# A change to a kernel

A Trainium2 kernel in Tile. Each change is traced through the code before it is run; then its result is given, and at the end why.

## The inputs

From the reference program:

~~~python
D_MODEL = 1024
BATCH = 1
SEQ = 1024
DEPTH = 1
GDN_HEADS = 8
GDN_DK = 128
GDN_DV = 128
GDN_CONV = 4
GDN_CHUNK = 64
MLA_HEADS = 8
MLA_Q_RANK = 384
MLA_KV_RANK = 256
MLA_NOPE = 128
MLA_ROPE = 64
MLA_V = 128
ROPE_THETA = 10000.0
Q_BLOCK = 128
D_FF = 2816
FFN_CONV = 3
EPS = 1e-6
SPLIT_SIZES = (
    3 * GDN_HEADS * GDN_DK if GDN_DK == GDN_DV else 2 * GDN_HEADS * GDN_DK + GDN_HEADS * GDN_DV,
    GDN_HEADS * GDN_DV,
    GDN_HEADS,
    GDN_HEADS,
    MLA_Q_RANK,
    MLA_KV_RANK,
    MLA_ROPE,
    D_MODEL,
    D_MODEL,
)
D_IN = sum(SPLIT_SIZES)
kernel_name = "hybrid_gdn_mla_convffn_block"
_drawn_inputs = setup_inputs
def setup_inputs(seed: int = 0) -> dict:
    key = jax.random.key(seed)
    ks = jax.random.split(key, 24)
    L, D = DEPTH, D_MODEL
    nrm = lambda k, shape, fan: jax.random.normal(k, shape, jnp.float32) * (fan ** -0.5)
    gain = lambda k, n: 1.0 + 0.05 * jax.random.normal(k, (L, n), jnp.float32)
    a_log = jnp.log(jax.random.uniform(ks[3], (L, GDN_HEADS), jnp.float32, 1.0, 16.0))
    dt = jnp.exp(jax.random.uniform(ks[4], (L, GDN_HEADS), jnp.float32, math.log(1e-3), math.log(1e-1)))
    dt_bias = dt + jnp.log(-jnp.expm1(-dt))
    return {
        "x": jax.random.normal(ks[0], (BATCH, SEQ, D), jnp.float32),
        "norm_mix_g": gain(ks[1], D),
        "w_in": nrm(ks[2], (L, D, D_IN), D),
        "conv_qkv_w": nrm(ks[5], (L, GDN_CONV, SPLIT_SIZES[0]), GDN_CONV),
        "gdn_a_log": a_log,
        "gdn_dt_bias": dt_bias,
        "gdn_norm_g": gain(ks[6], GDN_DV),
        "mla_q_norm_g": gain(ks[7], MLA_Q_RANK),
        "w_uq": nrm(ks[8], (L, MLA_Q_RANK, MLA_HEADS * (MLA_NOPE + MLA_ROPE)), MLA_Q_RANK),
        "mla_kv_norm_g": gain(ks[9], MLA_KV_RANK),
        "w_ukv": nrm(ks[10], (L, MLA_KV_RANK, MLA_HEADS * (MLA_NOPE + MLA_V)), MLA_KV_RANK),
        "w_o_gdn": nrm(ks[11], (L, GDN_HEADS * GDN_DV, D), GDN_HEADS * GDN_DV),
        "w_o_mla": nrm(ks[12], (L, MLA_HEADS * MLA_V, D), MLA_HEADS * MLA_V),
        "w_out": nrm(ks[13], (L, D, D), D),
        "norm_ffn_g": gain(ks[14], D),
        "w_up": nrm(ks[15], (L, D, 2 * D_FF), D),
        "conv_ffn_w": nrm(ks[16], (L, FFN_CONV, 2 * D_FF), FFN_CONV),
        "w_down": nrm(ks[17], (L, D_FF, D), D_FF),
        "norm_final_g": 1.0 + 0.05 * jax.random.normal(ks[18], (D,), jnp.float32),
    }
def setup_inputs(seed=0):
    import zlib
    import numpy as np
    out = dict(_drawn_inputs(seed))
    spreads = {}
    factors = {'gdn_norm_g': 14.728, 'mla_q_norm_g': 8.0, 'mla_kv_norm_g': 8.0, 'norm_ffn_g': 5.809}
    for name, (base, spread) in spreads.items():
        noise = np.random.default_rng([zlib.crc32(name.encode()), seed]).standard_normal(out[name].shape)
        drawn = base * np.exp(spread * noise) if base else spread * noise
        out[name] = __import__('jax').numpy.asarray(drawn.astype(out[name].dtype))
    for name, factor in factors.items():
        out[name] = (out[name] * factor).astype(out[name].dtype)
    return out
~~~

## The kernel

This version passes the check below. Parts that the changes do not touch are left out, as marked.

~~~python
from contextlib import ExitStack
import numpy as np
import concourse.bass as bass
import concourse.tile as tile
from concourse import mybir
F32 = mybir.dt.float32
F32R = mybir.dt.float32r
BF16 = mybir.dt.bfloat16
AF = mybir.ActivationFunctionType
ALU = mybir.AluOpType
AX = mybir.AxisListType
PSUM = bass.MemoryType.PSUM
DRAM = bass.MemoryType.DRAM
P = 128
S = 1024
D = 1024
NS = S // P
KD = D // P
H = 8
QR, KVR, ROPE = 384, 256, 64
DFF = 2816
NF = DFF // P
EPS = 1e-6
SCALE = float(128 + ROPE) ** -0.5
BIG = 1e30
OFF_GATE = 3072
OFF_TOK = 4096
N_TOK0 = 400
N_TOK1 = 320
N_TOK = N_TOK0 + N_TOK1
OFF_GA = 4816
OFF_GB = 5840
N_C = QR + KVR + ROPE
BLK = 16
NB = P // BLK
# ... lines 36 to 58 left out
class GdnPools:
    EARLY = ("bt", "dt", "xx", "tt", "mb", "xb", "xtmp", "xc", "kq0", "ma0", "vhat0", "ktok0", "xt0")
    def __init__(self, early, late):
        self.early, self.late = early, late
    def tile(self, shape, dtype, name, **kw):
        return (self.early if name in self.EARLY else self.late).tile(shape, dtype, name=name, **kw)
def f(ap):
    return ap.bitcast(F32)
class Block:
    def __init__(self, ctx, tc, ins, out, dbg=None):
        self.ctx, self.tc, self.nc = ctx, tc, tc.nc
        self.i, self.out, self.dbg = ins, out, dbg
        self.const = self.pool(ctx, "const")
        self.dram = ctx.enter_context(tc.tile_pool(name="dram", bufs=1, space=DRAM))
        self.load_constants()
    def dump(self, name, ap):
        if self.dbg is not None and name in self.dbg:
            self.nc.sync.dma_start(out=self.dbg[name], in_=ap)
    def load_constants(self):
        nc, const = self.nc, self.const
        mats = const.tile([P, 7, P], F32, name="mats")
        nc.scalar.dma_start(out=mats[:, 0, :], in_=self.i["c_mats"][:, 0, :])
        self.ident, self.tri, self.strict, self.ones = (mats[:, n, :] for n in range(4))
        self.blk, self.lvl = mats[:, 4, :], {BLK: mats[:, 5, :], 2 * BLK: mats[:, 6, :]}
        self.mats = mats
        pw = const.tile([P, 2, NS], F32, name="pw")
        nc.vector.memset(pw[:, 0, :], -0.5)
        nc.vector.memset(pw[:, 1, :], 0.5)
        self.mhalf, self.phalf = pw[:, 0, :], pw[:, 1, :]
    def after(self, ins, prev):
        if prev is not None:
            self.tc.add_manual_dep(ins.ins, prev.ins.name,
                                   mybir.DependencyInfo(mybir.DependencyClass.NoSync, mybir.DependencyReason.DATA), reason="order")
        return ins
    def load_small(self, stage):
# ... lines 94 to 96 left out
        neg = stage.tile([P, 2, P], F32, name="neg")
        nc.sync.dma_start(out=neg, in_=i["c_mats"][:, 7:9, :])
        bfm = const.tile([P, 3, P], BF16, name="bfm")
# ... lines 100 to 102 left out
        eye = const.tile([NS * NB, BLK, BLK], F32, name="eye")
        nc.gpsimd.memset(eye, 0.0)
        for j in range(BLK):
            nc.gpsimd.memset(eye[:, j, j:j + 1], 1.0)
        self.eye_blk = eye
        rows = stage.tile([P, 3, P], F32, name="rows")
# ... lines 109 to 116 left out
        cols = const.tile([P, 3, P], F32, name="cols")
        ps = self.bank("sc", (P, 4, P))
        for n in range(3):
            nc.tensor.transpose(ps[:, n, :], rows[:, n, :], self.ident)
        nc.scalar.copy(out=cols, in_=ps[:, 0:3, :])
        self.cw = cols[:, 0, 0:96].rearrange("p (j n) -> p n j", j=4)
        self.g_c, self.g_gdn = cols[:, 0, 96:101], cols[:, 0, 101:102]
        self.cf = cols[:, 1:3, :].rearrange("p a b -> p (a b)")[:, :3 * 2 * NF].rearrange("p (j n) -> p n j", j=3)
        ad = const.tile([P, 2, H], F32, name="ad")
# ... lines 126 to 128 left out
    def pool(self, c, name, bufs=1, **kw):
        return c.enter_context(self.tc.tile_pool(name=name, bufs=bufs, reuse_waits="tile", **kw))
    def phase(self, c, name, weights, banks):
        self.wp, self.wt = self.pool(c, name), weights
        self.banks = {t: (self.pool(c, f"{name}_{t}", n, space=PSUM), t) for t, n in banks}
    def wtile(self, tag, part, kt, n, dt=F32R):
        size, bufs = self.wt[tag]
        t = self.wp.tile([P, size], dt, name=tag + part, bufs=bufs)
        return t[:, :kt * n].rearrange("p (k n) -> p k n", k=kt)
    def bank(self, tag, shape=(P, 512)):
        pool, name = self.banks[tag]
        return pool.tile(list(shape), F32, name=name)
    def rope_tile(self, pool):
        rope = pool.tile([P, 2, NS, ROPE], F32, name="rope")
        self.rope_c, self.rope_s = rope[:, 0], rope[:, 1]
        return rope
    def load_w(self, src, kt, n, keep=None, tag="w"):
        nc = self.nc
        raw = self.wtile("raw", "", kt, n, F32)
        nc.sync.dma_start(out=raw, in_=src)
        if keep is None:
            hi, lo = self.wtile(tag, "hi", kt, n), self.wtile(tag, "lo", kt, n)
        else:
            hi, lo = keep
        nc.scalar.copy(out=hi, in_=raw)
        nc.vector.tensor_tensor(out=lo, in0=raw, in1=f(hi), op=ALU.subtract)
        return hi, lo
    def rows(self, w):
        return w.rearrange("(k p) n -> p k n", p=P)
    def rstd(self, pool, ss, n, name):
        nc = self.nc
        m = ss.shape[-1]
        ms = pool.tile([P, m], F32, name=name + "_ms")
        nc.vector.tensor_scalar(out=ms, in0=ss, scalar1=1.0 / n, scalar2=EPS, op0=ALU.mult, op1=ALU.add)
        r = pool.tile([P, m], F32, name=name + "_r")
        nc.gpsimd.tensor_tensor(out=r, in0=ms, in1=self.mhalf[:, :m], op=ALU.pow)
        return r
    def mm3(self, ps, l, r, first, last):
        nc = self.nc
        (lh, ll), (rh, rl) = l, r
        nc.tensor.matmul(ps, lhsT=ll, rhs=rh, start=first, stop=False)
        nc.tensor.matmul(ps, lhsT=lh, rhs=rh, start=False, stop=False)
        nc.tensor.matmul(ps, lhsT=lh, rhs=rl, start=False, stop=last)
    def proj(self, ps, w, rhs):
        nc = self.nc
        wh, wl = w
        halves = [(ps[:, n, :], slice(n * 512, (n + 1) * 512)) for n in range(2)]
        for k, (rh, rl) in enumerate(rhs):
            for o, c in halves:
                nc.tensor.matmul(o, lhsT=wl[:, k, :], rhs=rh[:, c], start=k == 0, stop=False)
            for o, c in halves:
                nc.tensor.matmul(o, lhsT=wh[:, k, :], rhs=rh[:, c], start=False, stop=False)
                nc.tensor.matmul(o, lhsT=wh[:, k, :], rhs=rl[:, c], start=False, stop=k == len(rhs) - 1)
    def norm_transpose(self, xt, gb, pool, hT, s, tag):
        nc = self.nc
        h = pool.tile([P, D], F32, name="h")
        ss = pool.tile([P, 1], F32, name="ss")
# ... lines 186 to 188 left out
        for half in range(2):
            ps = self.bank(tag, (P, 4, P))
            for k in range(4):
                kk = half * 4 + k
                nc.tensor.transpose(ps[:, k, :], h[:, kk * P:(kk + 1) * P], self.ident)
            hi = hT[0][:, half * 4:half * 4 + 4, s * P:(s + 1) * P]
            lo = hT[1][:, half * 4:half * 4 + 4, s * P:(s + 1) * P]
            nc.scalar.copy(out=hi, in_=ps)
            nc.vector.tensor_tensor(out=lo, in0=ps, in1=f(hi), op=ALU.subtract)
    def mix_in(self, hT):
        nc, tc, i = self.nc, self.tc, self.i
        with ExitStack() as c:
            p1 = self.pool(c, "p1", 2)
            p1c = self.pool(c, "p1c", 1)
            gb = p1c.tile([P, D], F32, name="gmix")
            whi = p1c.tile([P, KD, N_TOK], F32R, name="wt_hi")
            wlo = p1c.tile([P, KD, N_TOK], F32R, name="wt_lo")
            ab = p1c.tile([P, NS, 2 * H], F32, name="ab")
            cT = p1c.tile([P, 6, S], F32, name="cT")
            for s in range(NS):
                xt = p1.tile([P, D], F32, name="xt")
# ... lines 210 to 219 left out
            for s in range(NS):
# ... lines 221 to 230 left out
                cn = p1.tile([P, N_C], F32, name="cn")
                ss = p1.tile([P, 2], F32, name="ssc")
# ... lines 233 to 241 left out
                t2 = p1.tile([P, ROPE], F32, name="t2")
# ... lines 243 to 253 left out
                nc.scalar.activation(out=cT[:, 4, cs], in_=tb[:, 0, :], func=AF.Copy, scale=self.g_c[:, 4:5])
                nc.scalar.copy(out=cT[:ROPE, 5, cs], in_=tb[:ROPE, 1, :])
            for t in range(5):
                nc.gpsimd.dma_start(out=self.c_dram[t], in_=cT[:, t, :])
            nc.gpsimd.dma_start(out=self.kp_dram, in_=cT[:ROPE, 5, :])
            self.decays(p1c, ab)
    def decays(self, pool, ab):
# ... lines 261 to 263 left out
        t = lambda name: pool.tile(sh, F32, name=name)
# ... lines 265 to 284 left out
        na = pool.tile([P, H], F32, name="na")
        nc.scalar.activation(out=na, in_=self.a_log, func=AF.Exp)
        nc.vector.tensor_scalar(out=na, in0=na, scalar1=-1.0, scalar2=None, op0=ALU.mult)
        mk = lambda name: self.const.tile(sh, F32, name=name)
# ... lines 289 to 297 left out
    def gdn_conv(self, g, hT, col, out=None):
# ... lines 299 to 301 left out
        self.proj(ps, w, hT)
        src = ps.rearrange("p a b -> p (a b)")
        acc = g.tile([P, S], F32, name="acc", bufs=3)
        n = col // P
        nc.scalar.activation(out=acc, in_=src, func=AF.Copy, scale=self.cw[:, n, 3:4])
        for j in (2, 1, 0):
            d = 3 - j
            nc.vector.scalar_tensor_tensor(out=acc[:, d:], in0=src[:, :S - d], scalar=self.cw[:, n, j:j + 1],
                                           in1=acc[:, d:], op0=ALU.mult, op1=ALU.add)
        nc.scalar.activation(out=acc if out is None else out, in_=acc if out is None else acc.rearrange("p (c i) -> p c i", i=P), func=AF.Silu)
        return acc
    def gdn_gate(self, g, hT, h):
        gate = g.tile([P, S], F32, name="gate")
        w = self.load_w(self.rows(self.i["w_in"][0][:, OFF_GATE + h * P:OFF_GATE + (h + 1) * P]), KD, P)
        ps = self.bank("mm", (P, 2, 512))
        self.proj(ps, w, hT)
        self.nc.scalar.activation(out=gate, in_=ps.rearrange("p a b -> p (a b)"), func=AF.Silu)
        return gate
    def gdn_prepare(self, g, h, kq, vt):
# ... lines 321 to 323 left out
        ktok = g.tile([P, NS, P], F32, name=f"ktok{h % 2}")
        vhat = g.tile([P, NS, P], F32, name=f"vhat{h % 2}")
        junk = g.tile([P, P], BF16, name="junkp")
        st = lambda name, w=NS: g.tile([P, w], F32, name=name, bufs=2)
        ssk, nk, nrm, cj, cje, ssq = st("ssk"), st("nk"), st("nrm"), st("cj"), st("cje"), st("ssq")
        for half in range(2):
            ps = sm()
            for c in range(4):
                nc.tensor.transpose(ps[:, c, :], kq[:, half * 4 + c, 0, :], self.ident)
            nc.scalar.copy(out=ktok[:, half * 4:half * 4 + 4, :], in_=ps)
        for c in range(NS):
            nc.scalar.activation(out=junk, in_=ktok[:, c, :], func=AF.Square, accum_out=ssk[:, c:c + 1])
        nc.vector.tensor_scalar(out=nk, in0=ssk, scalar1=EPS, scalar2=None, op0=ALU.add)
        nc.gpsimd.tensor_tensor(out=nrm, in0=nk, in1=self.phalf, op=ALU.pow)
        nc.vector.reciprocal(out=cj, in_=nk)
        nc.vector.tensor_tensor(out=cj, in0=cj, in1=self.beta[:, h, :], op=ALU.mult)
        nc.vector.tensor_tensor(out=cje, in0=cj, in1=self.ed[:, h, :], op=ALU.mult)
        lg = g.tile([P, NS, P], F32, name="bt", bufs=2)
        nc.gpsimd.tensor_tensor(out=lg, in0=bcc(self.strict), in1=self.glog[:, h, :].unsqueeze(2).to_broadcast([P, NS, P]), op=ALU.mult)
        dt = g.tile([P, NS, P], F32, name="dt")
        for half in range(2):
# ... lines 345 to 356 left out
        sqq = g.tile([P, S], F32, name="bt", bufs=2)
        nc.gpsimd.tensor_tensor(out=sqq.rearrange("p (c i) -> p c i", i=P), in0=kq[:, :, 1, :], in1=kq[:, :, 1, :], op=ALU.mult)
        ps = self.bank("pp")
        for c in range(NS):
            nc.tensor.matmul(ps[:, c:c + 1], lhsT=sqq[:, c * P:(c + 1) * P], rhs=self.ones[:, 0:1], start=True, stop=True)
        nc.vector.tensor_scalar(out=ssq, in0=ps[:, :NS], scalar1=EPS, scalar2=EPS * P, op0=ALU.add, op1=ALU.mult)
        ma = g.tile([P, NS, 2, P], F32, name=f"ma{h % 2}")
# ... lines 364 to 369 left out
        md = self.md_dram[h % 2]
        nc.gpsimd.dma_start(out=bass.AP(md.tensor, md.offset, [[P, P], [plane, NS], [1, P]]), in_=ma[:, :, 0, :])
        mb = g.tile([NS * NB, BLK, BLK], F32, name="mb")
        got = nc.gpsimd.dma_start(out=mb, in_=bass.AP(md.tensor, md.offset, [[plane // NB, NS * NB], [P, BLK], [1, BLK]]))
        return dict(ktok=ktok, vhat=vhat, ma=ma, cje=cje, ssq=ssq, mb=mb, got=got)
    def gdn_blocks(self, g, h, mb, after=None):
        nc = self.nc
        xd = self.xd_dram[h % 2]
        xb = g.tile([NS * NB, BLK, BLK], F32, name="xb")
        self.after(nc.vector.tensor_copy(out=xb, in_=self.eye_blk), after)
        tmp = g.tile([NS * NB, BLK, BLK], F32, name="xtmp")
        for j in range(BLK - 1):
            n, w = BLK - 1 - j, j + 1
            sh = [NS * NB, n, w]
            nc.vector.tensor_tensor(out=tmp[:, :n, :w], in0=mb[:, j, w:].unsqueeze(2).to_broadcast(sh),
                                    in1=xb[:, j, :w].unsqueeze(1).to_broadcast(sh), op=ALU.mult)
            nc.vector.tensor_tensor(out=xb[:, w:, :w], in0=xb[:, w:, :w], in1=tmp[:, :n, :w], op=ALU.subtract)
        nc.gpsimd.dma_start(out=xd.rearrange("(p n) -> p n", p=NS * NB), in_=xb.rearrange("p i c -> p (i c)"))
        xc = g.tile([P, NS, BLK], F32, name="xc", bufs=2)
        nc.gpsimd.dma_start(out=xc, in_=bass.AP(xd.tensor, xd.offset, [[BLK, P], [NB * BLK * BLK, NS], [1, BLK]]))
        return xc
    def gdn_inverse(self, g, h, ma, xc, got):
# ... lines 392 to 396 left out
        xx = g.tile([P, NS, P], F32, name="xx")
        shx = [P, NS, NB, BLK]
        nc.gpsimd.tensor_tensor(out=xx.rearrange("p c (a i) -> p c a i", a=NB), in0=xc.unsqueeze(2).to_broadcast(shx),
                                in1=self.blk.rearrange("p (a i) -> p a i", a=NB).unsqueeze(1).to_broadcast(shx), op=ALU.mult)
        xt = g.tile([P, NS, P], F32, name=f"xt{h % 2}")
        for cs, cc in halves:
            ps = bank()
            for n, c in enumerate(cc):
                nc.tensor.transpose(ps[:, n, :], xx[:, c, :], self.ident)
            nc.scalar.copy(out=xt[:, cs, :], in_=ps)
        tt = g.tile([P, NS, P], F32, name="tt")
        hp = P // 2
        for b in (BLK, 2 * BLK):
            bt = g.tile([P, NS, P], F32, name="bt", bufs=2)
            self.after(nc.gpsimd.tensor_tensor(out=bt, in0=mt, in1=bcc(self.lvl[b]), op=ALU.mult), got)
            for cs, cc in halves:
                ps = bank()
                for n, c in enumerate(cc):
                    nc.tensor.matmul(ps[:, n, :], lhsT=bt[:, c, :], rhs=xx[:, c, :], start=True, stop=True)
                nc.scalar.copy(out=tt[:, cs, :], in_=ps)
                ps = bank()
                for n, c in enumerate(cc):
                    nc.tensor.matmul(ps[:, n, :], lhsT=tt[:, c, :], rhs=xt[:, c, :], start=True, stop=True)
                nc.vector.tensor_tensor(out=xt[:, cs, :], in0=xt[:, cs, :], in1=ps, op=ALU.subtract)
                m = P if b == BLK else hp
                ps = bank()
                for n, c in enumerate(cc):
                    nc.tensor.transpose(ps[:m, n, :m], xt[:m, c, :m], self.ident[:m, :m])
                nc.scalar.copy(out=xx[:m, cs, :m], in_=ps[:m, :, :m])
        for cs, cc in halves:
            ps = bank()
            for n, c in enumerate(cc):
                nc.tensor.matmul(ps[hp:, n, :hp], lhsT=ma[:hp, c, 0, hp:], rhs=xx[:hp, c, :hp], start=True, stop=True)
            nc.scalar.copy(out=tt[hp:, cs, :hp], in_=ps[hp:, :, :hp])
            ps = bank()
            for n, c in enumerate(cc):
# ... lines 433 to 435 left out
    def gdn_scan(self, g, h, kq, pre, xt):
# ... lines 437 to 439 left out
        small = lambda name, b=2: g.tile([P, P], F32, name=name, bufs=b)
        o = g.tile([P, NS, P], F32, name="o")
        sso = g.tile([P, NS], F32, name="sso", bufs=2)
        state = mid = None
        for c in range(NS):
# ... lines 445 to 457 left out
            y = small("y")
            nc.scalar.copy(out=y, in_=ps[:, :P])
            old = state
            if c < NS - 1:
# ... lines 462 to 471 left out
            if c == 0:
                nc.scalar.copy(out=o[:, c, :], in_=ps[:, :P])
            else:
                nc.tensor.matmul(ps[:, P:2 * P], lhsT=kq[:, c, 1, :], rhs=old, start=True, stop=True)
                o1 = small("o1")
                nc.scalar.copy(out=o1, in_=ps[:, :P])
                ins = nc.vector.scalar_tensor_tensor(out=o[:, c, :], in0=ps[:, P:2 * P], scalar=self.eg[:, h, c:c + 1], in1=o1,
                                                     op0=ALU.mult, op1=ALU.add)
                mid = ins if c == 4 else mid
            junk = g.tile([P, P], BF16, name="junk")
            nc.scalar.activation(out=junk, in_=o[:, c, :], func=AF.Square, accum_out=sso[:, c:c + 1])
        return o, sso, mid
    def gdn_finish(self, g, h, o, sso, ssq, gate):
        nc = self.nc
        ro = g.tile([P, NS], F32, name="ro", bufs=2)
        nc.vector.scalar_tensor_tensor(out=sso, in0=sso, scalar=1.0 / P, in1=ssq, op0=ALU.mult, op1=ALU.add)
        nc.gpsimd.tensor_tensor(out=ro, in0=sso, in1=self.mhalf, op=ALU.pow)
        nc.vector.tensor_tensor(out=o, in0=o, in1=ro.unsqueeze(2).to_broadcast([P, NS, P]), op=ALU.mult)
        for half in range(2):
# ... lines 491 to 494 left out
            nc.vector.scalar_tensor_tensor(out=gate[:, cs], in0=ps.rearrange("p a b -> p (a b)"), scalar=self.g_gdn, in1=gate[:, cs],
                                           op0=ALU.mult, op1=ALU.mult)
        nc.gpsimd.dma_start(out=self.oa_dram[h], in_=gate)
    def gdn(self, hT):
        with ExitStack() as c:
            g = GdnPools(self.pool(c, "ga"), self.pool(c, "gb"))
            kq, vt, pre, xt = {}, {}, {}, {}
            def keys(h):
                kq[h] = g.tile([P, NS, 2, P], F32, name=f"kq{h % 2}")
                self.gdn_conv(g, hT, 1024 + h * P, kq[h][:, :, 0, :])
                self.gdn_conv(g, hT, h * P, kq[h][:, :, 1, :])
            def values(h):
                vt[h] = self.gdn_conv(g, hT, 2048 + h * P)
            def prepare(h):
                pre[h] = self.gdn_prepare(g, h, kq[h], vt.pop(h))
            def blocks(h, after=None):
                pre[h]["xc"] = self.gdn_blocks(g, h, pre[h]["mb"], after)
            def inverse(h):
                xt[h] = self.gdn_inverse(g, h, *(pre[h][n] for n in ("ma", "xc", "got")))
# ... lines 514 to 539 left out
    GATES = {H - 2: (2 * H - 4, 2 * H - 3, 2 * H - 2), H - 1: (2 * H - 1,)}
    def branch_gate(self, g, hT, n):
        nc = self.nc
        w = self.load_w(self.rows(self.i["w_in"][0][:, OFF_GA + n * P:OFF_GA + (n + 1) * P]), KD, P)
        ps = self.bank("mm", (P, 2, 512))
        self.proj(ps, w, hT)
        t = g.tile([P, S], F32, name="acc", bufs=3)
        nc.scalar.activation(out=t, in_=ps.rearrange("p a b -> p (a b)"), func=AF.Sigmoid)
        nc.scalar.dma_start(out=self.sg_dram[n], in_=t)
    def mla(self):
        nc = self.nc
        with ExitStack() as c:
            self.phase(c, "wb", dict(raw=(768, 2), w=(384, 2), v=(512, 1), r=(768, 1)), (("mm", 2), ("tr", 2), ("po", 1), ("pj", 1)))
            m = self.pool(c, "mlac")
            slot = lambda name, shape=(P, S): m.tile(list(shape), F32R, name=name)
            qk_slot = lambda u: [[slot(f"{n}{u}_{x}") for x in ("hi", "lo")] for n in ("q", "k")]
            v_slot = lambda u: [slot(f"v{u}_{x}", (P, NS, P)) for x in ("hi", "lo")]
            q_slot = lambda u: slot(f"qst{u}", (P, 2, S))
            qk, vv, qs = {0: qk_slot(0)}, {0: v_slot(0)}, {1: q_slot(1)}
            rope = self.rope_tile(m)
            reserve = v_slot(2)
            qs[0], vv[1] = q_slot(0), v_slot(1)
            self.kst, self.kph = slot("kst"), slot("kph")
            cT = [None] * 5
            for t in (2, 1, 0, 4, 3):
                cT[t] = (slot(f"c{t}_hi"), slot(f"c{t}_lo"))
            self.cq, self.ckv = cT[0:3], cT[3:5]
            m2 = self.pool(c, "mla2")
            def latent(*which):
                for t in which:
                    raw = m2.tile([P, S], F32, name="pr", bufs=2)
                    nc.sync.dma_start(out=raw, in_=self.c_dram[t])
                    nc.scalar.copy(out=cT[t][0], in_=raw)
                    nc.vector.tensor_tensor(out=cT[t][1], in0=raw, in1=f(cT[t][0]), op=ALU.subtract)
            def rope_key():
                raw = m2.tile([P, S], F32, name="pr", bufs=2)
                for u in range(2):
                    nc.sync.dma_start(out=raw[u * ROPE:(u + 1) * ROPE], in_=self.kp_dram)
                nc.scalar.copy(out=self.kph[:ROPE], in_=raw[:ROPE])
                nc.scalar.copy(out=self.kst[ROPE:], in_=raw[ROPE:])
                nc.vector.tensor_tensor(out=self.kst[:ROPE], in0=raw[:ROPE], in1=f(self.kph[:ROPE]), op=ALU.subtract)
            def qpe(h0):
                w = self.load_w_heads("r", self.i["w_uq"][0], 3, h0, 4, P, ROPE)
                pair = [qs[h0 // 2], qs[h0 // 2 + 1]]
                return lambda s, *tags: self.mla_qpe(m2, s, w, pair, *tags)
            def values(h0):
                w = self.load_w_heads("v", self.i["w_ukv"][0], 2, h0, 2, P, P)
                return lambda s2, *tags: self.mla_v(s2, w, vv[h0], vv[h0 + 1], *tags)
            def qk_of(h, *tags):
                def parts():
                    for u, src, rhs, sc in ((1, self.i["w_ukv"][0][:, h * 256:h * 256 + P], self.ckv, 1.0),
                                            (0, self.i["w_uq"][0][:, h * 192:h * 192 + P], self.cq, SCALE)):
                        w = self.load_w(self.rows(src), len(rhs), P)
                        for n in range(2):
                            yield lambda: self.mla_qk(w, rhs, n, sc, qk[h][u], *tags)
                return parts()
            latent(3, 4)
            proj, stepv = qk_of(0, "mm"), values(0)
            for u in range(2):
                next(proj)()
            for s2 in range(NS // 2):
                stepv(s2, "mm")
            latent(0, 1, 2)
            for part in proj:
                part()
            rope_key()
            nc.sync.dma_start(out=rope, in_=self.i["c_rope"])
            step = qpe(0)
            for s in range(NS):
                step(s, "mm", "mm" if s % 2 else "tr")
            for h in range(H):
                proj = None
                if h + 1 < H:
                    qk[h + 1] = qk_slot((h + 1) % 2)
                    proj = qk_of(h + 1)
                if h % 2 == 1 and h + 1 < H:
                    for u in (1, 2):
                        vv[h + u] = v_slot((h + u) % 3)
                    stepv = values(h + 1)
                if h == 2:
                    qs[2], qs[3] = q_slot(2), q_slot(0)
                    step = qpe(4)
                for b in range(NS):
                    self.mla_attend(m2, h, b, qk[h], qs[h // 2][:, h % 2, :], vv[h])
                    if proj and b % 2 == 0:
                        next(proj)()
                    if b % 2 == 1:
                        if h % 2 == 1 and h + 1 < H:
                            stepv(b // 2)
                        if h in (2, 3):
                            step((h - 2) * 4 + b // 2)
    def load_w_heads(self, tag, w, kt, h0, nh, off, width):
        nc = self.nc
        src = w.rearrange("(k p) (h e) -> p k h e", p=P, h=H)
        raw = self.wtile("raw", "", kt, nh * width, F32)
        for k in range(kt):
            nc.sync.dma_start(out=raw[:, k].rearrange("p (h e) -> p h e", h=nh), in_=src[:, k, h0:h0 + nh, off:off + width])
        wh, wl = self.wtile(tag, "hi", kt, nh * width), self.wtile(tag, "lo", kt, nh * width)
        nc.scalar.copy(out=wh, in_=raw)
        nc.vector.tensor_tensor(out=wl, in0=raw, in1=f(wh), op=ALU.subtract)
        return wh, wl
    def mla_qpe(self, m, s, w, out, tag="pj", ttag="tr"):
        nc = self.nc
        wh, wl = w
        cs = slice(s * P, (s + 1) * P)
        ps = self.bank(tag)
        for k, (rh, rl) in enumerate(self.cq):
            self.mm3(ps[:, :256], (rh[:, cs], rl[:, cs]), (wh[:, k, :], wl[:, k, :]), k == 0, k == 2)
        q = ps[:, :256].rearrange("p (h e) -> p h e", h=4)
        qr = m.tile([P, 4, ROPE], F32, name="qr")
        t2 = m.tile([P, 4, ROPE], F32, name="qr2")
        bc = lambda ap, w: ap.unsqueeze(1).to_broadcast([P, 4, w])
        hf = ROPE // 2
        for o, i0, tab, wd in ((qr, q, self.rope_c[:, s, :], ROPE), (t2[:, :, :hf], q[:, :, hf:], self.rope_s[:, s, :hf], hf),
                               (t2[:, :, hf:], q[:, :, :hf], self.rope_s[:, s, hf:], hf)):
            nc.vector.scalar_tensor_tensor(out=o, in0=i0, scalar=SCALE, in1=bc(tab, wd), op0=ALU.mult, op1=ALU.mult)
        nc.gpsimd.tensor_tensor(out=qr, in0=qr, in1=t2, op=ALU.add)
        qs = m.tile([P, 4, 2, ROPE], F32R, name="qs")
        nc.scalar.copy(out=qs[:, :, 0, :], in_=qr)
        nc.gpsimd.tensor_tensor(out=qs[:, :, 1, :], in0=qr, in1=f(qs[:, :, 0, :]), op=ALU.subtract)
        pt = self.bank(ttag, (P, 4, P))
        for hh in range(4):
            nc.tensor.transpose(pt[:, hh, :], f(qs[:, hh]).rearrange("p a b -> p (a b)"), self.ident)
        for u in range(2):
            nc.scalar.copy(out=out[u][:, :, cs], in_=pt[:, 2 * u:2 * u + 2, :])
    def mla_v(self, s2, w, va, vb, tag="pj"):
        nc = self.nc
        wh, wl = w
        ps = self.bank(tag, (P, 2, 2, P))
        for u in range(2):
            cs = slice((2 * s2 + u) * P, (2 * s2 + u + 1) * P)
            for k, (rh, rl) in enumerate(self.ckv):
                self.mm3(ps[:, u].rearrange("p h e -> p (h e)"), (rh[:, cs], rl[:, cs]),
                         (wh[:, k, :], wl[:, k, :]), k == 0, k == 1)
        o = slice(2 * s2, 2 * s2 + 2)
        for hh, (vh, vl) in enumerate((va, vb)):
            nc.scalar.copy(out=vh[:, o, :], in_=ps[:, :, hh, :])
            nc.vector.tensor_tensor(out=vl[:, o, :], in0=ps[:, :, hh, :], in1=f(vh[:, o, :]), op=ALU.subtract)
    def mla_qk(self, w, rhs, n, sc, out, tag="pj"):
        nc = self.nc
        ps = self.bank(tag)
        cs = slice(n * 512, (n + 1) * 512)
        for k, (rh, rl) in enumerate(rhs):
            self.mm3(ps, (w[0][:, k, :], w[1][:, k, :]), (rh[:, cs], rl[:, cs]), k == 0, k == len(rhs) - 1)
        hi, lo = out[0][:, cs], out[1][:, cs]
        nc.scalar.activation(out=hi, in_=ps, func=AF.Copy, scale=sc)
        nc.vector.scalar_tensor_tensor(out=lo, in0=ps, scalar=sc, in1=f(hi), op0=ALU.mult, op1=ALU.subtract)
    def mla_attend(self, m, h, b, qk, qst, v):
        nc = self.nc
        (qh, ql), (kh, kl) = qk
        vh, vl = v
        g, r = b // 2, b % 2
        if r == 0:
            self.pt = tuple(m.tile([P, 8 if g % 2 else 6, 256], F32R, name=f"{n}{g % 2}") for n in ("pt_hi", "pt_lo"))
        pth, ptl = self.pt
        nk = (b + 1) * P
        parts = 1 if nk <= 512 else 2
        w = nk // parts
        qc = slice(b * P, b * P + P)
        ps = self.bank("mm", (P, 2, 512))
        terms = [(ql[:, qc], kh), (qh[:, qc], kh), (qh[:, qc], kl),
                 (qst[:, qc], self.kst), (qst[0:ROPE, qc], self.kph[0:ROPE])]
        for t, (l, rr) in enumerate(terms):
            for n in range(parts):
                nc.tensor.matmul(ps[:, n, :w], lhsT=l, rhs=rr[:, n * w:(n + 1) * w], start=t == 0,
                                 stop=t == len(terms) - 1 and n != parts - 1)
        nc.tensor.matmul(ps[:, parts - 1, w - P:w], lhsT=self.identb, rhs=self.negq, start=False, stop=True)
        sc = ps[:, :parts, :w]
        nm = m.tile([P, 1], F32, name="nm", bufs=4)
        nc.vector.tensor_reduce(out=nm, in_=sc, axis=AX.XY, op=ALU.max, negate=True)
        pr = m.tile([P, S], F32, name="pr", bufs=2)
        sm = m.tile([P, 1], F32, name="smx", bufs=4)
        nc.scalar.activation(out=pr[:, :nk].rearrange("p (a b) -> p a b", a=parts), in_=sc, func=AF.Exp, bias=nm, accum_out=sm)
        rs = m.tile([P, 1], F32, name="rsx", bufs=4)
        nc.vector.reciprocal(out=rs, in_=sm)
        nc.vector.tensor_scalar(out=pr[:, :nk], in0=pr[:, :nk], scalar1=rs, scalar2=None, op0=ALU.mult)
        for j0 in range(0, b + 1, 4):
            j1 = min(j0 + 4, b + 1)
            pt = self.bank("tr", (P, 4, P))
            for j in range(j0, j1):
                nc.tensor.transpose(pt[:, j - j0, :], pr[:, j * P:(j + 1) * P], self.ident)
            hi = pth[:, j0:j1, r * P:(r + 1) * P]
            lo = ptl[:, j0:j1, r * P:(r + 1) * P]
            nc.scalar.copy(out=hi, in_=pt[:, :j1 - j0, :])
            nc.vector.tensor_tensor(out=lo, in0=pt[:, :j1 - j0, :], in1=f(hi), op=ALU.subtract)
        if r == 0:
            return
        po = self.bank("po")
        for j in range(b + 1):
            q0 = P if j == b else 0
            self.mm3(po[:, q0:256], (vh[:, j, :], vl[:, j, :]), (pth[:, j, q0:], ptl[:, j, q0:]), j == 0, j == b)
        ob = m.tile([P, 256], F32, name="ob", bufs=2)
        nc.scalar.copy(out=ob, in_=po[:, :256])
        nc.scalar.dma_start(out=self.ob_dram[h, :, g * 256:(g + 1) * 256], in_=ob)
    def quad(self, pool, name):
        return [pool.tile([P, 4, S], F32R, name=f"{name}_{x}") for x in ("hi", "lo")]
    def load_split(self, quads, src):
        nc = self.nc
        for k in range(8):
            hi, lo = (t[:, k % 4, :] for t in quads[k // 4])
            raw = self.wtile("raw", "", 1, S, F32)[:, 0, :]
            nc.sync.dma_start(out=raw, in_=src[k])
            nc.scalar.copy(out=hi, in_=raw)
            nc.vector.tensor_tensor(out=lo, in0=raw, in1=f(hi), op=ALU.subtract)
        return [(quads[k // 4][0][:, k % 4, :], quads[k // 4][1][:, k % 4, :]) for k in range(8)]
    def merge_branch(self, pool, mg, o, w_o, first):
        nc = self.nc
        for n in range(KD):
            w = self.load_w(self.rows(w_o[:, n * P:(n + 1) * P]), KD, P)
            sg = pool.tile([P, S], F32, name="sg", bufs=2)
            nc.sync.dma_start(out=sg, in_=self.sg_dram[n if first else KD + n])
            ps = self.bank("mm", (P, 2, 512))
            self.proj(ps, w, o)
            y = ps.rearrange("p a b -> p (a b)")
            if first:
                nc.vector.tensor_tensor(out=mg[:, n, :], in0=y, in1=sg, op=ALU.mult)
            else:
                nc.vector.tensor_tensor(out=sg, in0=y, in1=sg, op=ALU.mult)
                nc.gpsimd.tensor_tensor(out=mg[:, n, :], in0=mg[:, n, :], in1=sg, op=ALU.add)
    def out_proj(self, pool, mg, x2, w_out, gain, s):
        nc = self.nc
        cs = slice(s * P, (s + 1) * P)
        m = mg[:, :, cs]
        nc.sync.dma_start(out=x2[:, s, :], in_=self.i["x"][0, cs, :])
        parts = []
        for half in range(2):
            mk = m[:, half * 4:half * 4 + 4, :]
            mh, ml = (pool.tile([P, 4, P], F32R, name=n, bufs=2) for n in ("mh", "ml"))
            nc.scalar.copy(out=mh, in_=mk)
            nc.vector.tensor_tensor(out=ml, in0=mk, in1=f(mh), op=ALU.subtract)
            parts += [(mh[:, k, :], ml[:, k, :]) for k in range(4)]
        ps = self.bank("mm", (P, 2, 512))
        halves = [(ps[:, n, :], slice(n * 512, (n + 1) * 512)) for n in range(2)]
        for k, ((wh, wl), (mh, ml)) in enumerate(zip(w_out, parts)):
            for o, ns in halves:
                nc.tensor.matmul(o, lhsT=ml, rhs=wh[:, ns], start=k == 0, stop=False)
            for o, ns in halves:
                nc.tensor.matmul(o, lhsT=mh, rhs=wh[:, ns], start=False, stop=False)
                nc.tensor.matmul(o, lhsT=mh, rhs=wl[:, ns], start=False, stop=k == KD - 1)
        nc.vector.tensor_tensor(out=x2[:, s, :], in0=ps.rearrange("p a b -> p (a b)"), in1=x2[:, s, :], op=ALU.add)
        ss = pool.tile([P, 1], F32, name="ss", bufs=2)
        row = x2[:, s, :].rearrange("p (k n) -> p k n", k=KD)
        nc.scalar.activation(out=m, in_=row, func=AF.Square, accum_out=ss)
        r = self.rstd(pool, ss, D, "rs")
        nc.vector.scalar_tensor_tensor(out=m, in0=row, scalar=r, in1=gain.rearrange("p (k n) -> p k n", k=KD), op0=ALU.mult, op1=ALU.mult)
    def transpose_rows(self, mg, quad, k0, s):
        nc = self.nc
        cs = slice(s * P, (s + 1) * P)
        ps = self.bank("sm", (P, 4, P))
        for k in range(4):
            nc.tensor.transpose(ps[:, k, :], mg[:, k0 + k, cs], self.ident)
        hi, lo = quad[0][:, :, cs], quad[1][:, :, cs]
        nc.scalar.copy(out=hi, in_=ps)
        nc.vector.tensor_tensor(out=lo, in0=ps, in1=f(hi), op=ALU.subtract)
    def tail(self):
        nc, i = self.nc, self.i
        with ExitStack() as c:
            big = self.pool(c, "big")
            quad = [self.quad(big, f"a{u}") for u in range(2)]
            x2 = self.pool(c, "x2").tile([P, NS, D], F32, name="x2")
            self.phase(c, "wc", dict(raw=(1024, 2), w=(1024, 2)), (("mm", 3), ("sm", 2)))
            with ExitStack() as cr:
                mg = self.pool(cr, "mg", side="right").tile([P, KD, S], F32, name="mg")
                with ExitStack() as cb:
                    rb = self.pool(cb, "bigb", side="right")
                    with ExitStack() as c2:
                        p2 = self.pool(c2, "sgp")
                        o = self.load_split(quad, self.oa_dram)
                        self.merge_branch(p2, mg, o, i["w_o_gdn"][0], True)
                        qb = self.quad(rb, "b")
                        quad[0] = self.quad(big, "a0")
                        o = self.load_split([qb, quad[0]], self.ob_dram)
                        self.merge_branch(p2, mg, o, i["w_o_mla"][0], False)
                    gain = self.pool(c, "gain")
                    gb = gain.tile([P, D], F32, name="gain")
                    nc.sync.dma_start(out=gb, in_=i["norm_ffn_g"].partition_broadcast(P))
                    with ExitStack() as c2:
                        p2 = self.pool(c2, "outp")
                        quad[1], qb = self.quad(big, "a1"), self.quad(rb, "b")
                        w_out = self.load_split([quad[1], qb], [i["w_out"][0, k * P:(k + 1) * P, :] for k in range(KD)])
                        quad[0] = self.quad(big, "a0")
                        for s in range(NS):
                            self.out_proj(p2, mg, x2, w_out, gb, s)
                            if s:
                                self.transpose_rows(mg, quad[0], 0, s - 1)
                        self.transpose_rows(mg, quad[0], 0, NS - 1)
                quad[1] = self.quad(big, "a1")
                for s in range(NS):
                    self.transpose_rows(mg, quad[1], 4, s)
            h2 = [(quad[k // 4][0][:, k % 4, :], quad[k // 4][1][:, k % 4, :]) for k in range(KD)]
            self.ffn(c, h2, x2, gain)
    def ffn(self, c, h2, x2, gain):
        nc, i = self.nc, self.i
        with ExitStack() as c:
            pool = self.pool(c, "ffn")
            gf = gain.tile([P, D], F32, name="gain")
            nc.sync.dma_start(out=gf, in_=i["norm_final_g"].partition_broadcast(P))
            groups = [(f0, f0 + 1) for f0 in range(0, NF - 2, 2)] + [(NF - 2,), (NF - 1,)]
            acts = {}
            def up(ft):
                us = []
                for part in range(2):
                    n = ft + part * NF
                    w = self.load_w(self.rows(i["w_up"][0][:, n * P:(n + 1) * P]), KD, P)
                    ps = self.bank("mm", (P, 2, 512))
                    self.proj(ps, w, h2)
                    src = ps.rearrange("p a b -> p (a b)")
                    acc = pool.tile([P, S], F32, name="u", bufs=3)
                    nc.scalar.activation(out=acc, in_=src, func=AF.Copy, scale=self.cf[:, n, 2:3])
                    for j in (1, 0):
                        d = 2 - j
                        nc.vector.scalar_tensor_tensor(out=acc[:, d:], in0=src[:, :S - d], scalar=self.cf[:, n, j:j + 1],
                                                       in1=acc[:, d:], op0=ALU.mult, op1=ALU.add)
                    us.append(acc)
                nc.scalar.activation(out=us[0], in_=us[0], func=AF.Silu)
                ah = pool.tile([P, S], F32R, name="a_hi", bufs=4)
                al = pool.tile([P, S], F32R, name="a_lo", bufs=4)
                eng = nc.vector if ft == NF - 1 else nc.gpsimd
                eng.tensor_tensor(out=us[0], in0=us[0], in1=us[1], op=ALU.mult)
                nc.scalar.copy(out=ah, in_=us[0])
                nc.vector.tensor_tensor(out=al, in0=us[0], in1=f(ah), op=ALU.subtract)
                acts[ft] = (ah, al)
            def down(group, last):
                ws = [self.load_w_down(pool, ft) for ft in group]
                for s in range(NS):
                    cs = slice(s * P, (s + 1) * P)
                    for n in range(2):
                        ns = slice(n * 512, n * 512 + 512)
                        ps = self.bank("sm")
                        for t, ft in enumerate(group):
                            (ah, al), (wh, wl) = acts[ft], ws[t]
                            self.mm3(ps, (ah[:, cs], al[:, cs]), (wh[:, 0, ns], wl[:, 0, ns]), t == 0, t == len(group) - 1)
                        nc.vector.tensor_tensor(out=x2[:, s, ns], in0=x2[:, s, ns], in1=ps, op=ALU.add)
                    if last:
                        o = pool.tile([P, S], F32, name="u", bufs=3)
                        ss = pool.tile([P, 1], F32, name="fs", bufs=2)
                        nc.scalar.activation(out=o, in_=x2[:, s, :], func=AF.Square, accum_out=ss)
                        r = self.rstd(pool, ss, D, "fr")
                        nc.vector.scalar_tensor_tensor(out=o, in0=x2[:, s, :], scalar=r, in1=gf, op0=ALU.mult, op1=ALU.mult)
                        nc.sync.dma_start(out=self.out[0, s * P:(s + 1) * P, :], in_=o)
            for n, group in enumerate(groups):
                for ft in group:
                    up(ft)
                if n:
                    down(groups[n - 1], False)
            down(groups[-1], True)
    def load_w_down(self, pool, ft):
        hi, lo = (pool.tile([P, 1, D], F32R, name=n, bufs=2) for n in ("dhi", "dlo"))
        return self.load_w(self.i["w_down"][0, ft * P:(ft + 1) * P, :].unsqueeze(1), 1, D, keep=(hi, lo))
    def run(self):
        tc = self.tc
        self.c_dram = self.dram.tile([5, P, S], F32, name="c_dram")
        self.kp_dram = self.dram.tile([ROPE, S], F32, name="kp_dram")
        self.oa_dram = self.dram.tile([H, P, S], F32, name="oa_dram")
        self.ob_dram = self.dram.tile([H, P, S], F32, name="ob_dram")
        self.md_dram = [self.dram.tile([NS * (P * P + P)], F32, name=f"md{n}_dram") for n in range(2)]
        self.xd_dram = [self.dram.tile([NS * NB * BLK * BLK], F32, name=f"xd{n}_dram") for n in range(2)]
        self.sg_dram = self.dram.tile([2 * KD, P, S], F32, name="sg_dram")
        with ExitStack() as c:
            self.phase(c, "wa", dict(raw=(1024, 3), w=(1024, 2)), (("mm", 2), ("pp", 2), ("sc", 2)))
            hp = self.pool(c, "hT")
            hT = [hp.tile([P, KD, S], F32R, name=n) for n in ("hT_hi", "hT_lo")]
            self.mix_in(hT)
            self.gdn([(hT[0][:, k, :], hT[1][:, k, :]) for k in range(KD)])
        self.mla()
        self.tail()
def hybrid_block(tc, ins, out):
    with ExitStack() as ctx:
        Block(ctx, tc, ins, out).run()
_INS = ["x", "norm_mix_g", "w_in", "conv_qkv_w", "gdn_a_log", "gdn_dt_bias", "gdn_norm_g", "mla_q_norm_g", "w_uq",
        "mla_kv_norm_g", "w_ukv", "w_o_gdn", "w_o_mla", "w_out", "norm_ffn_g", "w_up", "conv_ffn_w", "w_down",
        "norm_final_g"]
_OUTS = [((1, 1024, 1024), "float32")]
def kernel(**inputs):
    import concourse.bacc as _bacc
    from concourse.bass_utils import run_bass_kernel_spmd as _run
    nc = _bacc.Bacc("TRN2", target_bir_lowering=False, num_devices=1)
    arrays, args = {}, {}
    host = {n: np.ascontiguousarray(inputs[n]) for n in _INS}
    host["c_mats"], host["c_rope"] = host_constants()
    for name, a in host.items():
        arrays[f"in_{name}_dram"] = a
        args[name] = nc.dram_tensor(f"in_{name}_dram", a.shape, mybir.dt.from_np(a.dtype), kind="ExternalInput").ap()
    shape, dtype = _OUTS[0]
    out = nc.dram_tensor("out_0_dram", shape, mybir.dt.from_np(np.dtype(dtype)), kind="ExternalOutput").ap()
# ... lines 925 to 929 left out
~~~

## The check

Each version is built for the chip and then run in the instruction-level simulator with its race detector on. The run must end, and the outputs must be finite and agree with the reference within bounds. A version can fail by a data race, a semaphore race, a deadlock, NaN or inf, wrong values, a read of memory that it has not written, or a refusal by the build. The simulator fills memory that was never written with NaN and refuses most reads of bytes that still belong to an earlier tile. Tile gives a tile its slot at its first write; tiles of one tag take their slots in the order in which the code first writes them, while other ready work may be reordered; a deadlock over slots is found when the kernel is built.

## Change 1, to the kernel above

~~~diff
--- before.py
+++ after.py
@@ -720,8 +720,9 @@
                 nc.tensor.transpose(pt[:, j - j0, :], pr[:, j * P:(j + 1) * P], self.ident)
             hi = pth[:, j0:j1, r * P:(r + 1) * P]
             lo = ptl[:, j0:j1, r * P:(r + 1) * P]
-            nc.scalar.copy(out=hi, in_=pt[:, :j1 - j0, :])
-            nc.vector.tensor_tensor(out=lo, in0=pt[:, :j1 - j0, :], in1=f(hi), op=ALU.subtract)
+            x1=nc.scalar.copy(out=hi, in_=pt[:, :j1 - j0, :])
+            x2=nc.vector.tensor_tensor(out=lo, in0=pt[:, :j1 - j0, :], in1=f(hi), op=ALU.subtract)
+            self.xx=getattr(self,'xx',{}); self.xx[h,b]=(x1,x2)
         if r == 0:
             return
         po = self.bank("po")
@@ -739,8 +740,10 @@
             hi, lo = (t[:, k % 4, :] for t in quads[k // 4])
             raw = self.wtile("raw", "", 1, S, F32)[:, 0, :]
             nc.sync.dma_start(out=raw, in_=src[k])
-            nc.scalar.copy(out=hi, in_=raw)
-            nc.vector.tensor_tensor(out=lo, in0=raw, in1=f(hi), op=ALU.subtract)
+            y1=nc.scalar.copy(out=hi, in_=raw)
+            y2=nc.vector.tensor_tensor(out=lo, in0=raw, in1=f(hi), op=ALU.subtract)
+            if src is self.oa_dram and k<6:
+                for x,y in zip(self.xx[7,k+2],(y1,y2)): self.after(x,y)
         return [(quads[k // 4][0][:, k % 4, :], quads[k // 4][1][:, k % 4, :]) for k in range(8)]
     def merge_branch(self, pool, mg, o, w_o, first):
         nc = self.nc
~~~

### Trace

1. The diff, hunk by hunk.
- Hunk 1, `mla_attend`: the scalar copy into `hi` (`pth`) and the vector subtract into `lo` (`ptl`) are unchanged. Their handles are stored as `self.xx[h,b]=(x1,x2)`.
- Hunk 2, `load_split`: the copy and subtract into the quad tiles are unchanged and named `y1`, `y2`. For `src is self.oa_dram and k<6`, `self.after(x,y)` is called on `self.xx[7,k+2]`. No tile, tag, bank or shape changes; only NoSync edges are added.

2. Are the keys present? The store sits inside the `j0` loop, before `if r == 0: return`, so every (h,b) has an entry, overwritten by the last `j0`. k = 0..5 reads keys (7,2)..(7,7). For b = 2, 3 the entry is `j0=0`; for b = 4..7 it is `j0=4`. In `tail`, `self.load_split(quad, self.oa_dram)` passes the same object, so the test is true in the first call only. No key is missing.

3. Direction of the edge. `after(ins, prev)` calls `add_manual_dep(ins.ins, prev.ins.name, ...)`. In `gdn_blocks`, `self.after(nc.vector.tensor_copy(out=xb, ...), after)` puts the new copy behind an earlier instruction, so the first argument waits on the second. Here `self.after(x,y)` makes x, the attention instruction of head 7, wait on y, the tail instruction traced later. The edge runs against program order. Engines match: `x1`, `y1` on ScalarE; `x2`, `y2` on VectorE. The 12 edges are: split of block (7,k+2) follows split k of `oa_dram`.

4. Does y(k) depend on x(7,k+2) by data? `y1` reads `raw`, loaded from `oa_dram[k]`, written by `nc.gpsimd.dma_start(out=self.oa_dram[h], in_=gate)` in the GDN phase. No attention result enters. Space can still tie the two phases.

5. Space held by `mla` during head 7, in KiB per partition; a `[P,S]` 4-byte slot is 4.
- Pool `wb`: raw 768×4×2 = 6; w hi/lo 384×4×2×2 = 6; v 512×4×2 = 4; r 768×4×2 = 6. Sum 22.
- Pool `mlac`: qk tags 0, 1: 8 slots = 32; v tags 0, 1, 2: 6 slots = 24; `qst0..2` at 8 each = 24; rope 2×8×64×4 B = 4; `kst`, `kph` 8; `cT` 10 slots = 40. Sum 132.
- Pool `mla2`: `pr` 8; `pt_*0` 6×256×4 B ×2 = 12; `pt_*1` 8×256×4 B ×2 = 16; `qr`, `qr2`, `qs` 4; `ob` 2; small stats. About 42.
Total about 196, plus `const` (`mats` 3.5, `cols` 1.5, `eye` 1, more). The Trainium skill, "SBUF — State Buffer", gives about 208 KiB usable. The tail's `big` (4 tags × 16 = 64) cannot sit beside this, so it reuses MLA bytes, and `reuse_waits="tile"` makes each write wait for the earlier tile there.

6. Which earlier tiles? Taking pools and tags in order of creation from the end of `const` (the left/right `side` argument points to a stack), offsets from that base:
- MLA: `wb` 0–22; qk0 22–38; v0 38–46; `qst1` 46–54; rope 54–58; v2 58–66; `qst0` 66–74; v1 74–82; `kst`, `kph` 82–90; `cT` 90–130 (c3 lo last); qk1 130–146; `qst2` 146–154; `mla2` above.
- Tail: `a0_hi` 0–16, `a0_lo` 16–32, `a1_hi` 32–48, `a1_lo` 48–64; `x2` 64–96; `wc` 96–120, raw first at 96–104.

7. What head 7 still reads. `qk[7] = qk_slot(1)`: 130–146. `vv[7] = v_slot((5+2)%3)` = v1: 74–82. `qs[3] = q_slot(0)`: 66–74. `kst`, `kph`: 82–90. All are above 64, where `big` ends. The `reserve = v_slot(2)` line before `qs[0], vv[1]` places them exactly past that boundary, which fits this layout.

8. What `big` and raw overlay. `wb` weights: last read by `qk_of(7)` during head 6; at h = 7, `proj = None` and `stepv` is skipped since `h + 1 < H` is false. qk0 and v0 belong to head 6. `qst1` serves heads 2, 3; rope ends at h = 3; v2 is `vv[5]`. The raw slots overlay `cT` tiles, last read in head 6's loop. Every release precedes head 7, so y(k) waits on nothing downstream of x(7,k+2).

9. Raw rotation, `raw=(1024, 2)`: load 2 waits for `y1`, `y2` of k = 0; load 5 for those of k = 3. The chain stays within the tail. k = 4, 5 write `a1`, offsets 32–64, covered in step 8. `load_split` takes no PSUM bank, so the `mm`, `tr`, `po` banks held by head 7 block none of it.

10. Queues. The sync queue carries no DMA in head 7 (`ob` leaves on `nc.scalar`), so the six loads are not stuck behind attention. Data edges on `pth`, `ptl`, quads remain; values are untouched.

11. Weighing. The riskiest new item is the backward edge x(7,2) after y(0): a cycle would form if `big` or raw overlaid a head-7 tile. The order of slots, `reserve = v_slot(2)` ahead of `qs[0], vv[1]`, keeps those above 64 KiB. The placement is inferred, so a deadlock at build is the remaining risk. A pass is expected.

Verdict before the run: it passes the check (chance of passing: 66 in 100).

### Result

The version deadlocked.

~~~text
DeadlockException: Deadlock detected!
Tile tr_10932 (needed by I-10933, InstMatmult from kernel.py::720) is waiting for a slot of tag 'tr' (without tag= or offset=, a tile's tag is its name) of pool 'wb_tr' (bufs=2); all of that tag's slots are held by tr_10866, tr_10887.
Tile pr_11013 (needed by I-11015, InstActivation from kernel.py::712) is waiting for a slot of tag 'pr' (without tag= or offset=, a tile's tag is its name) of pool 'mla2' (bufs=2); all of that tag's slots are held by pr_10926, pr_10957.
If the tiles on a line above must be live at the same time, raise bufs= for their tag or give some of them another tag.
  line 928, in kernel: with tile.TileContext(nc) as tc:
~~~

## Why change 1 failed

Another version passed the same check. Against the failing version:

~~~diff
--- before.py
+++ after.py
@@ -720,9 +720,8 @@
                 nc.tensor.transpose(pt[:, j - j0, :], pr[:, j * P:(j + 1) * P], self.ident)
             hi = pth[:, j0:j1, r * P:(r + 1) * P]
             lo = ptl[:, j0:j1, r * P:(r + 1) * P]
-            x1=nc.scalar.copy(out=hi, in_=pt[:, :j1 - j0, :])
-            x2=nc.vector.tensor_tensor(out=lo, in0=pt[:, :j1 - j0, :], in1=f(hi), op=ALU.subtract)
-            self.xx=getattr(self,'xx',{}); self.xx[h,b]=(x1,x2)
+            nc.scalar.copy(out=hi, in_=pt[:, :j1 - j0, :])
+            nc.vector.tensor_tensor(out=lo, in0=pt[:, :j1 - j0, :], in1=f(hi), op=ALU.subtract)
         if r == 0:
             return
         po = self.bank("po")
@@ -740,10 +739,8 @@
             hi, lo = (t[:, k % 4, :] for t in quads[k // 4])
             raw = self.wtile("raw", "", 1, S, F32)[:, 0, :]
             nc.sync.dma_start(out=raw, in_=src[k])
-            y1=nc.scalar.copy(out=hi, in_=raw)
-            y2=nc.vector.tensor_tensor(out=lo, in0=raw, in1=f(hi), op=ALU.subtract)
-            if src is self.oa_dram and k<6:
-                for x,y in zip(self.xx[7,k+2],(y1,y2)): self.after(x,y)
+            nc.gpsimd.tensor_copy(out=hi, in_=raw)
+            nc.gpsimd.tensor_tensor(out=lo, in0=raw, in1=f(hi), op=ALU.subtract)
         return [(quads[k // 4][0][:, k % 4, :], quads[k // 4][1][:, k % 4, :]) for k in range(8)]
     def merge_branch(self, pool, mg, o, w_o, first):
         nc = self.nc
~~~

The cause is `self.after(x,y)` in `load_split`. By the code of `after`, the first argument waits on the second, so the last `tr` evacuation of block k+2 of head 7 is ordered behind tail split k, which is traced later.

Counting tiles and instructions through `mla_attend` matches the ids:
- `tr_10866` is block 2 and `tr_10887` is block 3, 21 ids later.
- `pr_10926` and `tr_10932` are block 4.
- `pr_10957` is block 5 and `pr_11013` is block 6.

Block 2's bank was never freed, so `y1`/`y2` of k = 0 did not both issue. With both `tr` slots held, I-10933 cannot transpose block 4. Blocks 4 and 5 keep `pr`, and I-11015 stalls.

The message does not name what split 0 waits for. It is likely MLA space: `big` and `wc` open after `mla` closes its pools, those pools span about 196 KiB, and head 7 cannot release its part while stalled.

The deciding rule comes from the code and the message: an instruction ordered behind a later one deadlocks once the later one needs something the earlier must free. The same `tr` and `pr` buffer counts and the same reuse stand in the passing kernel, where no printed edge points backward.

Removing the `self.after` loop and `self.xx` cures the cycle. The move to `nc.gpsimd` is not needed: the kernel before change 1 keeps both lines on ScalarE and VectorE, has none of these edges, and passes.

On a chip. The build stops while the instructions are being ordered, so no program exists and nothing reaches a chip.

The trace in hindsight. Step 3 saw that "The edge runs against program order", and step 11 named the cycle. Step 8 dismissed it with "Every release precedes head 7, so y(k) waits on nothing downstream of x(7,k+2)", whose conclusion the held bank of block 2 contradicts already at k = 0; the message does not show which release, if any, comes late.

That claim rested on step 6, "Taking pools and tags in order of creation", a layout no printed line states, and on step 5's unchecked reading of `reuse_waits="tile"`. Step 7 offered `reserve = v_slot(2)` as placing tiles "exactly past that boundary". By its own numbers v2 spans 58–66, so `qst0` starts at 66, not 64, and the line confirms nothing.

The printed code showed `self.mla()` closing its pools before `self.tail()` opens `big` and `wc`, with only two `tr` slots. One late release therefore blocks head 7 from block 4. With no line closing that risk, the forecast should have been a deadlock. The sums in step 5 recount correctly.

To carry over. When a manual ordering edge makes an instruction wait on one traced later, in a phase whose pools open after the current ones close, check that a printed line frees every tile the later instruction writes before the waiting instruction runs. An inferred address layout does not close that question.
